# A change to a kernel

A Trainium2 kernel in Tile for eight cores. Each change is traced through the code before it is run; then its result is given, and at the end why.

## The inputs

From the reference program:

~~~python
D_MODEL = 1024
BATCH = 1
SEQ = 512
DEPTH = 1
D_MIX = D_MODEL
D_SSM = D_MIX // 2
SSM_GROUP = 16
N_SSM_GROUPS = D_SSM // SSM_GROUP
SSM_STATE = 64
D_ATTN = D_MIX - D_SSM
HEAD_DIM = 64
N_HEADS = D_ATTN // HEAD_DIM
N_KV_HEADS = 2
KV_REP = N_HEADS // N_KV_HEADS
D_KV = N_KV_HEADS * HEAD_DIM
D_IN = D_SSM + D_ATTN + 2 * D_KV
WINDOW = 128
BLOCK = WINDOW
ROPE_THETA = 500000.0
ROPE_DIM = HEAD_DIM // 4
D_FF = ((8 * D_MODEL // 3 + 255) // 256) * 256
RES_HALF = 0.5
EPS = 1e-6
NEG_INF = -1e30
DT_MIN = 1e-3
DT_MAX = 1e-1
kernel_name = "hymba_s5_swa_sink_macaron"
F32 = jnp.float32
~~~

The reference program's inputs, by name, type and shape, before any split over the cores:

~~~text
x: bfloat16 [1, 512, 1024]
ffn1_norm: bfloat16 [1, 1024]
ffn1_w_gate: bfloat16 [1, 1024, 2816]
ffn1_w_up: bfloat16 [1, 1024, 2816]
ffn1_w_down: bfloat16 [1, 2816, 1024]
mix_norm: bfloat16 [1, 1024]
w_in: bfloat16 [1, 1024, 1280]
ssm_A_re: bfloat16 [1, 32, 64]
ssm_A_im: bfloat16 [1, 32, 64]
ssm_log_dt: bfloat16 [1, 32]
ssm_B_re: bfloat16 [1, 32, 64, 16]
ssm_B_im: bfloat16 [1, 32, 64, 16]
ssm_C_re: bfloat16 [1, 32, 16, 64]
ssm_C_im: bfloat16 [1, 32, 16, 64]
ssm_D: bfloat16 [1, 512]
ssm_w_glu: bfloat16 [1, 512, 512]
ssm_b_glu: bfloat16 [1, 512]
attn_sinks: bfloat16 [1, 8]
ssm_out_norm: bfloat16 [1, 512]
attn_out_norm: bfloat16 [1, 512]
w_out: bfloat16 [1, 1024, 1024]
ffn2_norm: bfloat16 [1, 1024]
ffn2_w_gate: bfloat16 [1, 1024, 2816]
ffn2_w_up: bfloat16 [1, 1024, 2816]
ffn2_w_down: bfloat16 [1, 2816, 1024]
final_norm: bfloat16 [1024]
~~~

## The kernel

This version passes the check below. Parts that the changes do not touch are left out, as marked.

~~~python
import math
import numpy as np
import concourse.bass as bass
from concourse import mybir
from concourse.kernels.custom_comms.operand import DstId, remote_transfer
from concourse.libnrt import PhysicalAddress, get_dma_mask_from_physical, logical_to_physical_core_id
from concourse.masks import make_identity
AF = mybir.ActivationFunctionType
ALU = mybir.AluOpType
AX = mybir.AxisListType
BF = mybir.dt.bfloat16
F32 = mybir.dt.float32
HF = mybir.dt.float16
G8 = [list(range(8))]
ALL = ("core_a", "core_b", "hbm")
EPS = 1e-6
MAGIC = 12582912.0
def input_shard_spec():
    spec = {}
    for f in ("ffn1", "ffn2"):
        spec[f + "_w_gate"] = (None, None, ALL)
        spec[f + "_w_up"] = (None, None, ALL)
# ... lines 23 to 30 left out
NT = 9 + 9 + 64 + 64
# ... lines 32 to 35 left out
    nv = np.concatenate([n9, n9, n64, n64])[None, :].repeat(128, 0)
    ph = np.zeros((128, NT))
# ... lines 38 to 57 left out
        ang = pos[None, :] * inv[hd % 8][:, None]
# ... lines 59 to 68 left out
def _phys(arm, logical):
    return logical_to_physical_core_id(logical, arm.node_id_4, trn_type="TRN2")
def gather_send(cc, arm, slot, src, dst_of):
    rank = arm.logical % 8
    first = _phys(arm, arm.logical - rank)
    pa = PhysicalAddress.from_phys(first)
    cc.remote_dma_fused([remote_transfer(dst_ids=[DstId(rid=pa.rid, pnc=pa.pnc)],
                                         dma_engine_mask=get_dma_mask_from_physical(_phys(arm, arm.logical), first),
                                         remote_sem=cc.sems[slot].sem, src=src, dst=dst_of(rank))])
def gather_wait(cc, arm, slot, og):
    if arm.logical % 8 == 0:
        first = _phys(arm, arm.logical)
        total = sum(bin(get_dma_mask_from_physical(_phys(arm, arm.logical + r), first)).count("1") for r in range(8))
        cc.wait_inc(cc.sems[slot], total, acquire=[og])
def kernel(tc, ins, outs):
    nc = tc.nc
    with tc.sbuf_pool(name="sb", bufs=1) as sb, tc.psum_pool(name="ps", bufs=1) as ps:
        with tc.manual_schedule():
            _kernel(tc, nc, sb, ps, ins, outs[0])
def _kernel(tc, nc, sb, ps, ins, out):
    V, S, P, T = nc.vector, nc.scalar, nc.gpsimd, nc.tensor
    ctab = nc.inline_tensor(_const_tables(), name="ctab")
    ptab = nc.inline_tensor(_core_tables(), name="ptab")
    def st(shape, dt, name, tag=None):
        return sb.tile(shape, dt, name=name, tag=tag or name)
    NB = dict(A=2, B=2, C=2, D=1, E=1)
    def bank(tag, shape=(128, 512), dt=F32, name=None):
        return ps.tile(list(shape), dt, name=name or tag, tag=tag, bufs=NB[tag])
    ldt_b = st([128, 4], BF, "ldt_b")
    rowsA = st([16, 128], BF, "rowsA")
    S.dma_start(out=rowsA[0:4, :].rearrange("g (h s) -> g h s", h=2),
                in_=ins["ssm_A_re"][0].unsqueeze(1).to_broadcast([4, 2, 64]))
    S.dma_start(out=rowsA[4:8, :].rearrange("g (h s) -> g h s", h=2),
                in_=ins["ssm_A_im"][0].unsqueeze(1).to_broadcast([4, 2, 64]))
    S.dma_start(out=ldt_b[:], in_=ins["ssm_log_dt"][0:1, :].to_broadcast([128, 4]))
    P.dma_start(out=rowsA[8:16, :], in_=ins["ffn1_norm"][0].rearrange("(k p) -> k p", p=128))
    x_sb = st([128, 4, 1024], BF, "x_sb", tag="bigA")
    xv = ins["x"][0].rearrange("(p a) d -> p a d", a=4)
    for a in range(4):
        nc.sync.dma_start(out=x_sb[:, a, :], in_=xv[:, a, :])
    ct = st([128, 2 * NT + 201], F32, "ct")
    wg, wu, wd = {}, {}, {}
    def load_gu(f, k0, k1):
        if f not in wg:
            wg[f] = st([128, 8, 352], BF, f + "_wg")
            wu[f] = st([128, 8, 352], BF, f + "_wu")
        gv = ins[f + "_w_gate"][0].rearrange("(k p) n -> p k n", p=128)
        uv = ins[f + "_w_up"][0].rearrange("(k p) n -> p k n", p=128)
        for k in range(k0, k1, 2):
            nc.sync.dma_start(out=wg[f][:, k:k + 2, :], in_=gv[:, k:k + 2, :])
            nc.sync.dma_start(out=wu[f][:, k:k + 2, :], in_=uv[:, k:k + 2, :])
    def load_wd(f, gate=None):
        wd[f] = st([128, 3, 1024], BF, f + "_wd", tag="wd")
        if gate is not None:
            P.tensor_copy(wd[f][0:1, 0, 0:1], gate)
        dv = ins[f + "_w_down"][0]
        nc.sync.dma_start(out=wd[f][:, 0:2, :], in_=dv[0:256, :].rearrange("(m p) d -> p m d", p=128))
        nc.sync.dma_start(out=wd[f][0:96, 2, :], in_=dv[256:352, :])
    load_gu("ffn1", 0, 2)
    nc.sync.dma_start(out=ct[:], in_=ctab[:, :])
    load_gu("ffn1", 2, 8)
    rows = st([48, 128], BF, "rows")
    V.memset(rows[:], 0.0)
    nc.sync.dma_start(out=rows[0:8, :], in_=ins["mix_norm"][0].rearrange("(k p) -> k p", p=128))
    nc.sync.dma_start(out=rows[8:16, :], in_=ins["ffn2_norm"][0].rearrange("(k p) -> k p", p=128))
    nc.sync.dma_start(out=rows[16:24, :], in_=ins["final_norm"][:].rearrange("(k p) -> k p", p=128))
    nc.sync.dma_start(out=rows[24:28, :].rearrange("g (d c) -> g d c", c=16),
                in_=ins["ssm_out_norm"][0].rearrange("(d g c) -> g d c", g=4, c=16))
    nc.sync.dma_start(out=rows[28:32, :].rearrange("t (k h) -> t k h", h=64),
                in_=ins["attn_out_norm"][0].rearrange("(k t h) -> t k h", t=4, h=64))
    dD = ins["ssm_D"][0].rearrange("(g c) -> g c", c=16)
    nc.sync.dma_start(out=rows[32:36, :].rearrange("g (s c) -> g s c", c=16),
                in_=dD.unsqueeze(1).to_broadcast([4, 8, 16]))
    load_wd("ffn1")
    ident = st([128, 128], BF, "ident")
    make_identity(nc, ident[:])
    id16 = st([128, 128], HF, "id16")
    make_identity(nc, id16[:])
    ones = st([128, 128], BF, "ones")
    P.memset(ones[:], 1.0)
# ... lines 149 to 159 left out
        P.dma_start(out=crow[:, i, :].rearrange("r (h s) -> r h s", h=2),
                    in_=ins[n][0].rearrange("g c p -> (g c) p").unsqueeze(1).to_broadcast([64, 2, 64]))
    identf = st([128, 128], F32, "identf")
    P.tensor_copy(identf[:], ident[:])
    Qp = st([128, 4, 16, 16], HF, "Qp")
    P.memset(Qp[:, :, 0:7, :], 0.0)
    bbz = st([128, 4, 16], HF, "bbz")
    Gs = st([16, 4, 240], HF, "Gs")
    Tm = st([128, 4, 128], HF, "Tm")
    pid = nc.sync.partition_id()
    xo = st([64, 1024], BF, "xo")
    nc.sync.dma_start(out=xo[:], in_=ins["x"][0].rearrange("(j r) d -> r j d", r=8)[bass.ds(pid, 1), :, :].rearrange("o j d -> (o j) d"))
    w_in = st([128, 8, 1280], BF, "w_in", tag="bigB")
    wiv = ins["w_in"][0].rearrange("(k p) n -> p k n", p=128)
    for k in range(0, 8, 2):
        nc.sync.dma_start(out=w_in[:, k:k + 2, :], in_=wiv[:, k:k + 2, :])
    pt = st([128, 384], F32, "pt")
    nc.sync.dma_start(out=pt[:], in_=ptab[bass.ds(pid, 1), :, :].rearrange("o p f -> (o p) f"))
    skb = st([128, 8], BF, "skb")
    nc.sync.dma_start(out=skb[:], in_=ins["attn_sinks"][0:1, :].to_broadcast([128, 8]))
    bgl = st([4, 128], BF, "bgl")
    nc.sync.dma_start(out=bgl[:].rearrange("g (d c) -> g d c", c=16),
                      in_=ins["ssm_b_glu"][0].rearrange("(d g c) -> g d c", g=4, c=16))
    wgl = st([128, 4, 512], BF, "wgl")
# ... lines 184 to 187 left out
    for g in range(4):
        nc.sync.dma_start(out=wgl[:, g, :], in_=wglv[g])
    for g in range(2):
        nc.sync.dma_start(out=w_o[:, g, :], in_=wov[g])
    def t4(name, n=4):
        return st([128, n], F32, name)
    def bc_g(ap, n):
        return ap.unsqueeze(2).to_broadcast([128, 4, n])
    def bc_t(ap, n):
        return ap.unsqueeze(1).to_broadcast([128, 4, n])
    def bc_c(ap, n):
        return ap.unsqueeze(2).to_broadcast([128, n, 64])
    def bc_k(ap, n):
        return ap.unsqueeze(1).to_broadcast([128, n, 64])
    nv, ph = ct[:, 0:NT], ct[:, NT:2 * NT]
    sgn = ct[:, 2 * NT:2 * NT + 1]
    onesr = st([4, 4, 64], BF, "onesr")
    zer = st([128, 256], BF, "zer")
# ... lines 206 to 208 left out
    V.memset(Qbd[:], 0.0)
    V.tensor_scalar(onesr[:], ident[0:4, 0:4].unsqueeze(2).to_broadcast([4, 4, 64]), 2.0, None, op0=ALU.mult)
    for i in range(11):
        wm = bank("B", (128, 256), F32, "warm0")
        T.matmul(wm[:], zer[:, 0:128], zer[:], start=True, stop=True)
    xtp = [bank("CCDE"[i], (128, 2, 4, 128), BF, "xtp%d" % i) for i in range(4)]
    ptr = bank("A", (128, 16), BF, "ptr_g1")
    for a in range(4):
        for k in range(8):
            T.transpose(xtp[k // 2][:, k % 2, a, :], x_sb[:, a, k * 128:(k + 1) * 128], ident[:])
        if a == 0:
            for i in range(2):
                wm = bank("B", (128, 256), F32, "warm1")
                T.matmul(wm[:], zer[:, 0:128], zer[:], start=True, stop=True)
        if a == 1:
            T.transpose(ptr[:], rowsA[:], ident[0:16, 0:16])
        if a == 3:
            for i in range(4):
                wm = bank("B", (128, 256), F32, "warm2")
                T.matmul(wm[:], zer[:, 0:128], zer[:], start=True, stop=True)
    ss = st([128, 4], F32, "ss")
    junk = st([128, 1024], BF, "junk", tag="send0")
    junk2 = st([128, 1024], BF, "junk2", tag="send1")
    def sq_x(a):
        V.scalar_tensor_tensor(junk2[:], x_sb[:, a, :], 1.0, x_sb[:, a, :], op0=ALU.mult, op1=ALU.mult,
                               accum_out=ss[:, a:a + 1])
    sq_x(0)
    colsA = st([128, 16], F32, "colsA")
    V.tensor_copy(colsA[:], ptr[:])
    A_re, A_im, gain1 = colsA[:, 0:4], colsA[:, 4:8], colsA[:, 8:16]
    dtv = t4("dtv")
    S.activation(dtv[:], ldt_b[:], AF.Exp)
    for a in (1, 2):
        S.activation(junk[:], x_sb[:, a, :], AF.Square, accum_out=ss[:, a:a + 1])
    la, lb = t4("la"), t4("lb")
    V.tensor_mul(lb[:], A_im, dtv[:])
    V.tensor_mul(la[:], A_re, dtv[:])
    phi, rnd, tmpc = t4("phi"), t4("rnd"), t4("tmpc")
    rnd2 = t4("rnd2")
    ean = st([128, 4, 18], F32, "ean")
    V.tensor_scalar(phi[:], lb[:], 1.0 / (2 * math.pi), None, op0=ALU.mult)
    V.tensor_scalar(rnd[:], phi[:], MAGIC, None, op0=ALU.add)
    V.tensor_scalar(rnd[:], rnd[:], MAGIC, None, op0=ALU.subtract)
    V.tensor_sub(phi[:], phi[:], rnd[:])
    ang = st([128, 4, NT], F32, "ang")
    ang2 = st([128, 4, NT], F32, "ang2")
    hT = st([128, 8, 512], HF, "hT", tag="ogA")
    for k in range(8):
        o = hT[:, k, :].rearrange("p (h a j) -> p a j h", h=2, a=4)
        i = xtp[k // 2][:, k % 2, :, :].rearrange("p a (j h) -> p a j h", h=2)
        if k in (0, 1, 4, 5):
            V.tensor_scalar(o, i, gain1[:, k:k + 1], None, op0=ALU.mult)
        else:
            S.activation(o, i, AF.Copy, scale=gain1[:, k:k + 1])
    S.activation(junk[:], x_sb[:, 3, :], AF.Square, accum_out=ss[:, 3:4])
    V.tensor_mul(ean[:], bc_g(la[:], 18), bc_t(nv[:, 0:18], 18))
    S.activation(ean[:], ean[:], AF.Exp)
    S.preload_act_table_set("silu_and_others")
    V.tensor_scalar(tmpc[:], phi[:], 0.25, None, op0=ALU.add)
    V.tensor_scalar(rnd2[:], tmpc[:], MAGIC, None, op0=ALU.add)
    rs4 = st([128, 4], F32, "rs4")
    V.tensor_scalar(rnd2[:], rnd2[:], MAGIC, None, op0=ALU.subtract)
    V.tensor_scalar(rs4[:], ss[:], 1.0 / 1024, EPS, op0=ALU.mult, op1=ALU.add)
    P.tensor_tensor(rs4[:], rs4[:], neg_half[:], op=ALU.pow)
    V.tensor_sub(tmpc[:], tmpc[:], rnd2[:])
    V.tensor_mul(ang[:], bc_g(phi[:], NT), bc_t(nv, NT))
    V.tensor_add(ang[:], ang[:], bc_t(ph, NT))
    dgr = st([128, 4, 128], BF, "dgr")
    dgl = st([128, 4, 128], BF, "dgl")
    rsb = bank("D", name="rsb")
    rs4h = st([128, 4], BF, "rs4h")
    rs4l = st([128, 4], F32, "rs4l")
    V.tensor_copy(rs4h[:], rs4[:])
    V.tensor_scalar(ang2[:], ang[:], MAGIC, None, op0=ALU.add)
    V.tensor_sub(rs4l[:], rs4[:], rs4h[:])
    V.tensor_scalar(ang2[:], ang2[:], MAGIC, None, op0=ALU.subtract)
    V.tensor_sub(ang[:], ang[:], ang2[:])
    trg = st([128, 4, NT], F32, "trg")
    th, shb, sinb, cosb = t4("th"), t4("shb"), t4("sinb"), t4("cosb")
    S.activation(th[:], la[:], AF.Tanh, scale=0.5)
    S.activation(shb[:], phi[:], AF.Sin, scale=math.pi)
    S.activation(cosb[:], tmpc[:], AF.Sin, scale=2 * math.pi)
    S.activation(sinb[:], phi[:], AF.Sin, scale=2 * math.pi)
    for a in range(4):
        S.activation(dgr[:, a, :], ident[:], AF.Copy, scale=rs4[:, a:a + 1])
        S.activation(dgl[:, a, :], ident[:], AF.Copy, scale=rs4l[:, a:a + 1])
    S.activation(trg[:], ang[:], AF.Sin, scale=2 * math.pi)
    swp = st([128, 128], HF, "swp")
    V.tensor_copy(swp[:, 0:64], id16[:, 64:128])
    V.tensor_copy(swp[:, 64:128], id16[:, 0:64])
    rot = st([128, 128], HF, "rot")
    V.tensor_copy(rot[:], ct[:, 2 * NT + 1:2 * NT + 129])
    rho = st([128, 4, 64], F32, "rho")
    V.tensor_copy(rho[:], bc_g(ean[:, :, 8], 64))
    V.memset(rho[:, :, 0:1], 0.0)
    lam = st([128, 4, 18], F32, "lam")
    P.tensor_mul(lam[:], trg[:, :, 0:18], ean[:])
    L1, L2 = lam[:, :, 0:9], lam[:, :, 9:18]
    M1, M2 = trg[:, :, 18:82], trg[:, :, 82:146]
    e1 = ean[:, :, 1]
    tmp, em1, nr, ni, den, t5, zr, zi = (t4(n) for n in ("tmp", "em1", "nr", "ni", "den", "t5", "zr", "zi"))
    V.tensor_mul(den[:], A_re, A_re)
    V.tensor_mul(t5[:], A_im, A_im)
    V.scalar_tensor_tensor(em1[:], e1, 1.0, th[:], op0=ALU.add, op1=ALU.mult)
    V.tensor_mul(tmp[:], shb[:], shb[:])
    V.tensor_add(den[:], den[:], t5[:])
    V.tensor_mul(nr[:], em1[:], cosb[:])
    V.tensor_mul(ni[:], e1, sinb[:])
    V.reciprocal(den[:], den[:])
    V.scalar_tensor_tensor(nr[:], tmp[:], -2.0, nr[:], op0=ALU.mult, op1=ALU.add)
    V.tensor_mul(zr[:], nr[:], A_re)
    V.tensor_mul(t5[:], ni[:], A_im)
    V.tensor_mul(zi[:], ni[:], A_re)
    V.tensor_mul(tmp[:], nr[:], A_im)
    V.tensor_add(zr[:], zr[:], t5[:])
    V.tensor_sub(zi[:], zi[:], tmp[:])
# ... lines 325 to 329 left out
    Lr = st([128, 2, 4, 8], F32, "Lr")
    pin_s = st([128, 4, 8, 16], HF, "pin_s")
    pa, pb = st([128, 4, 8, 16], F32, "pa"), st([128, 4, 8, 16], F32, "pb")
    V.tensor_mul(bbr[:], Bre, bc_g(zr[:], 16))
    V.tensor_mul(tb[:], Bim, bc_g(zi[:], 16))
    V.tensor_mul(bbi[:], Bim, bc_g(zr[:], 16))
    V.tensor_mul(tb2[:], Bre, bc_g(zi[:], 16))
    V.tensor_sub(bbr[:], bbr[:], tb[:])
    V.tensor_add(bbi[:], bbi[:], tb2[:])
    rs_bc1 = st([128, 512], F32, "rs_bc1", tag="rsbc")
    prow = bank("E", (128, 192), BF, "prow")
    cols = st([128, 48], F32, "cols")
    cc_ri = st([128, 2, 4, 16], F32, "cc_ri")
    Cre, Cim = cc_ri[:, 0], cc_ri[:, 1]
# ... lines 344 to 346 left out
    def ffn1_mid():
        for a in range(4):
            T.matmul(rsb[:, a * 128:(a + 1) * 128], ones[:], dgr[:, a, :], start=True, stop=False)
            T.matmul(rsb[:, a * 128:(a + 1) * 128], ones[:], dgl[:, a, :], start=False, stop=True)
        S.copy(rs_bc1[:].rearrange("p (h a j) -> p a j h", h=2, a=4),
               rsb[:].rearrange("p (a j h) -> p a j h", a=4, h=2))
        T.transpose(prow[:, 0:48], rows[:], ident[0:48, 0:48])
        T.transpose(prow[:, 64:128], crow[:, 0, :], ident[0:64, 0:64])
        T.transpose(prow[:, 128:192], crow[:, 1, :], ident[0:64, 0:64])
        S.copy(cols[:], prow[:, 0:48])
        S.copy(cc_ri[:].rearrange("p i g c -> p (i g c)"), prow[:, 64:192])
        for t in range(8):
            S.copy(Lr[:, :, :, t], lam[:].rearrange("p g (i n) -> p i g n", i=2)[:, :, :, 7 - t])
        for g in range(4):
            P.tensor_mul(qa[:, g], bcl(L1[:, g, :], 9), bcb(Cre[:, g, :], 9))
            P.tensor_mul(qb[:, g], bcl(L2[:, g, :], 9), bcb(Cim[:, g, :], 9))
        P.tensor_add(qa[:], qa[:], qb[:])
        for g in range(4):
            P.tensor_mul(pa[:, g], bcl(Lr[:, 0, g, :], 8), bcb(bbr[:, g, :], 8))
            P.tensor_mul(pb[:, g], bcl(Lr[:, 1, g, :], 8), bcb(bbi[:, g, :], 8))
        P.tensor_add(pin_s[:], pa[:], pb[:])
    mws = (128, 128, 96)
    cut = ((0, 40), (40, 64))
    def part_of(ap, h):
        return ap.rearrange("p (s j) -> p s j", s=8)[:, :, cut[h][0]:cut[h][1]]
    def ffn_gu(f, hk, rs_bc, DT, mid, side, halves):
# ... lines 373 to 375 left out
        def mm(pp, w, m, k):
            T.matmul(pp[m][0:mws[m], :], w[:, k, m * 128:m * 128 + mws[m]], hk(k), start=(k == 0), stop=(k == 7))
# ... lines 378 to 383 left out
        for m in range(3):
# ... lines 385 to 391 left out
            for h in parts:
                shape = [128, 512] if h is None else [128, 8, cut[h][1] - cut[h][0]]
                v = (lambda ap: ap) if h is None else (lambda ap: part_of(ap, h))
                gs, us, ac = (st(shape, DT, "%s_%s%d%s" % (f, n, m, h or ""), tag="f%s%d%s" % (n, m, h or ""))
                              for n in ("gs", "us", "act"))
# ... lines 397 to 403 left out
            for h, gs, us, ac in zip(parts, gss, uss, acts):
                v = (lambda ap: ap) if h is None else (lambda ap: part_of(ap, h))
                V.tensor_mul(us[0:mw], v(pu[m][0:mw, :]), v(rs_bc[0:mw, :]))
            for gs, us, ac in zip(gss, uss, acts):
# ... lines 408 to 411 left out
    def ffn1_down(f, act, DT, fill):
# ... lines 413 to 415 left out
        with tc.collective(replica_groups=G8, shared_outs=[r[:] for r in recv], sems=4) as cc:
            pds = [bank("ABABCCAB"[dt], name="pd%d" % dt) for dt in range(4)]
            def down(dt, m):
                T.matmul(pds[dt][:], wd[f][0:mws[m], m, dt * 128:(dt + 1) * 128], act[m][0][0:mws[m], :],
                         start=(m == 0), stop=(m == 2))
            for dt in range(4):
                down(dt, 0)
                down(dt, 1)
            for pc, (a, b) in enumerate(pieces1):
                fill(pc, 0)
                for dt in range(a, b):
                    if dt >= 4:
# ... lines 428 to 430 left out
                    down(dt, 2)
                    o = send[pc][:, :, dt - a, :]
                    i = pds[dt][:].rearrange("p (s j) -> p s j", s=8)
                    if dt % 2 == 0:
                        V.tensor_scalar(o, i, 0.5, None, op0=ALU.mult)
                    else:
                        S.activation(o, i, AF.Copy, scale=0.5)
                fill(pc, 1)
                incs.append(cc.remote_dma_broadcast_einops(recv[pc][:].rearrange("p s a b -> p s (a b)"),
                                                           send[pc][:].rearrange("p s a b -> p s (a b)"),
                                                           remote_sem=cc.sems[pc], rearrange="R p S f -> S p R f"))
            for pc in range(4):
                cc.wait_inc(cc.sems[pc], incs[pc], acquire=[recv[pc][:]])
        return recv
    def reduce_piece(red, recv, pc):
        for r in range(8):
            T.matmul(red, ident[:], recv[pc][:, r, :, :], start=False, stop=(r == 7), skip_group_check=True)
    def load_ln_exp():
        S.preload_act_table_set("natural_log_exp_and_others")
    Q2 = st([128, 4, 8, 16], HF, "Q2")
    wpu = st([128, 8, 512], BF, "wpu", tag="ogB")
    mask = st([128, 2, 128], BF, "mask")
    sinkf, nsink = st([128, 1], F32, "sinkf"), st([128, 1], F32, "nsink")
    skj = st([128, 8], F32, "skj")
    rowsT = st([128, 2, 64], HF, "ropeT")
    def ffn1_after():
        for h in range(2):
            pG2 = bank("DE"[h], (16, 2, 240), F32, "pG2%d" % h)
            for g in range(2):
                T.matmul(pG2[:, g, :], bbz[:, 2 * h + g, :], Qp[:, 2 * h + g, 0:15, :].rearrange("p a c -> p (a c)"),
                         start=True, stop=True)
            V.tensor_copy(Gs[:, 2 * h:2 * h + 2, :], pG2[:])
        for b in range(8):
            nc.sync.dma_start(out=Tm[16 * b:16 * b + 16, :, :], in_=Gs[:, :, (7 - b) * 16:(7 - b) * 16 + 128])
        load_ln_exp()
    def wpu_copy(k):
        V.tensor_copy(wpu[:, k, :].rearrange("p (g d c) -> p g d c", g=4, c=16),
                      w_in[:, k, 0:512].rearrange("p (d g c) -> p g d c", g=4, c=16))
    dgD = st([128, 4, 128], BF, "dgD")
    def ffn1_side(m):
        if m == 0:
            V.tensor_copy(bbz[0:64], bbr[0:64])
            V.tensor_copy(bbz[64:128], bbi[64:128])
        else:
            S.activation(Qp[:, :, 7:16, :], qa[:], AF.Copy, scale=sgn)
    def ffn1_fill(pc, half):
        if half == 0:
            return
        if pc < 3:
            wpu_copy(2 * pc)
            wpu_copy(2 * pc + 1)
        if pc == 2:
            V.tensor_copy(rowsT[:].rearrange("p i j -> p (i j)"), pt[:, 0:128])
            S.copy(mask[:].rearrange("p a b -> p (a b)"), pt[:, 128:384])
            V.scalar_tensor_tensor(skj[:], skb[:], 1.0, ct[:, 2 * NT + 129:2 * NT + 137], op0=ALU.mult, op1=ALU.mult,
                                   accum_out=sinkf[:])
            V.tensor_scalar(nsink[:], sinkf[:], -1.0, None, op0=ALU.mult)
    act1 = ffn_gu("ffn1", lambda k: hT[:, k, :], rs_bc1, HF, ffn1_mid, ffn1_side, False)
    ffn1_after()
    recv1 = ffn1_down("ffn1", act1, HF, ffn1_fill)
    g_mix, g_f2, g_fin = cols[:, 0:8], cols[:, 8:16], cols[:, 16:24]
    g_out, Dcol = cols[:, 24:32], cols[:, 32:36]
    P.tensor_copy(w_o[0:1, 2, 0:1], recv1[3][0:1, 0, 0, 0:1])
    for g in range(2, 4):
        nc.sync.dma_start(out=w_o[:, g, :], in_=wov[g])
    cosT, sinT = rowsT[:, 0, :], rowsT[:, 1, :]
    reds = [bank("D", (128, 5, 64), F32, "red1a"), bank("E", (128, 2, 64), F32, "red1b")]
    def x_residual(red, k0, k1):
        for k in range(k0, k1):
            T.matmul(red[:, k - k0, :], xo[:, k * 128:(k + 1) * 128], ident[0:64, 0:64], start=(k == k0), stop=False,
                     skip_group_check=True)
    x_residual(reds[0], 0, 5)
    x_residual(reds[1], 5, 7)
    pint = bank("C", (128, 4, 2, 64), HF, "pint")
    for g in range(4):
        T.transpose(pint[:, g, :, :].rearrange("p i s -> p (i s)"), pin_s[:, g, :, :].rearrange("p t c -> p (t c)"), id16[:])
    Pin, Pinw = st([128, 4, 2, 64], HF, "Pin"), st([128, 4, 2, 64], HF, "Pinw")
    V.tensor_copy(Pin[:], pint[:])
    V.tensor_copy(Pinw[:, :, 0, :], pint[:, :, 1, :])
    V.tensor_copy(Pinw[:, :, 1, :], pint[:, :, 0, :])
    wpu_copy(6)
    wpu_copy(7)
    reduce_piece(reds[0][:, 0:2, :], recv1, 0)
    reduce_piece(reds[0][:, 2:5, :], recv1, 1)
    pq2 = bank("C", (128, 4, 8, 16), F32, "pq2")
    T.matmul(pq2[:], swp[:], Qp[:, :, 8:16, :], start=True, stop=True)
    S.copy(Q2[:], pq2[:])
    pu4 = bank("A", (128, 4, 64), F32, "pu4")
    pkv = bank("B", (128, 2, 64), F32, "pkv")
    pq4 = bank("A", (128, 4, 64), F32, "pq4")
    for pp in (pu4, pkv, pq4):
        T.matmul(pp[:].rearrange("p a b -> p (a b)"), ident[:], zer[:, 0:pp.shape[1] * 64], start=True, stop=False,
                 skip_group_check=True)
    reds.append(bank("C", (128, 1, 64), F32, "red1c"))
    x_residual(reds[2], 7, 8)
    reduce_piece(reds[1][:], recv1, 2)
    def rstd_fin(pss, div, e, name):
        r = st([128, 64], F32, name)
        S.activation(r[:], pss[:], AF.Ln, scale=1.0 / div, bias=epsc[:, e:e + 1])
        S.activation(r[:], r[:], AF.Exp, scale=-0.5)
        return r
    def sumsq(tag, sqs, n, name):
        pss = bank(tag, (128, 64), F32, name + "_p")
        for i in range(n):
            T.matmul(pss[:], ones[:], sqs[:, i, :], start=(i == 0), stop=(i == n - 1))
        return pss
    h1 = st([128, 8, 64], HF, "h1")
    sq1 = st([128, 8, 64], BF, "sq1")
    pss1 = bank("C", (128, 64), F32, "pss1")
    def proj_u(k0, k1):
        for k in range(k0, k1):
            for g in range(4):
                T.matmul(pu4[:, g, :], wpu[:, k, g * 128:(g + 1) * 128], h1[:, k, :],
                         start=False, stop=(k == 7), skip_group_check=True)
    def proj_ss(k0, k1):
        for k in range(k0, k1):
            T.matmul(pss1[:], ones[:], sq1[:, k, :], start=(k == 0), stop=(k == 7))
    x1T = st([128, 8, 64], F32, "x1T")
    cuts1 = ((0, 5), (5, 7), (7, 8))
    for i, (a, b) in enumerate(cuts1):
        if i == 2:
            reduce_piece(reds[2][:], recv1, 3)
        S.activation(sq1[:, a:b, :], reds[i][:], AF.Square)
        V.tensor_mul(h1[:, a:b, :], reds[i][:], bc_c(g_mix[:, a:b], b - a))
    proj_ss(0, 7)
    proj_u(0, 1)
    proj_ss(7, 8)
    proj_u(1, 8)
    rs1 = rstd_fin(pss1, 1024.0, 0, "rs1")
    for k in range(8):
        for g in range(2):
            T.matmul(pkv[:, g, :], w_in[:, k, 1024 + g * 128:1152 + g * 128], h1[:, k, :],
                     start=False, stop=(k == 7), skip_group_check=True)
    def proj_q(k0, k1):
      for k in range(k0, k1):
        for t in range(4):
            for kv in range(2):
                c0 = 512 + kv * 256 + t * 64
                T.matmul(pq4[64 * kv:64 * kv + 64, t, :], w_in[:, k, c0:c0 + 64], h1[:, k, :],
                         start=False, stop=(k == 7), skip_group_check=True)
    us = st([128, 4, 64], HF, "us")
    U = st([128, 4, 64], HF, "U")
    V.tensor_mul(us[:], pu4[:], bc_k(rs1[:], 4))
    kvs = st([128, 2, 64], HF, "kvs")
    kb, kc, ksn = (st([128, 64], HF, n) for n in ("kb", "kc", "ksn"))
    V.tensor_mul(kb[:], pkv[:, 0, :], rs1[:])
    V.tensor_mul(ksn[:], kb[:], sinT)
    V.tensor_mul(kc[:], kb[:], cosT)
    proj_q(0, 4)
    prk = bank("B", (128, 64), F32, "prk")
    T.matmul(prk[:], rot[:], ksn[:], start=True, stop=False)
    T.matmul(prk[:], id16[:], kc[:], start=False, stop=True)
    V.tensor_mul(kvs[:, 1, :], pkv[:, 1, :], rs1[:])
    V.tensor_copy(kvs[:, 0, :], prk[:])
    S.preload_act_table_set("exp_and_others")
    S.copy(x1T[:, 0:5, :], reds[0][:])
    qraw, qcs, qsn = (st([128, 4, 64], HF, n) for n in ("qraw", "qcs", "qsn"))
    rsqj = st([128, 4, 16], F32, "rsqj")
    rsq = t4("rsq")
    V.tensor_mul(rsqj[:].rearrange("p b j -> p (b j)"), rs1[:], ct[:, 2 * NT + 137:2 * NT + 201])
    V.tensor_reduce(rsq[:], rsqj[:], axis=AX.X, op=ALU.add)
    nrsq = t4("nrsq")
    for g in range(4):
        V.tensor_scalar(dgD[:, g, :], ident[:], cols[:, 32 + g:33 + g], None, op0=ALU.mult)
    V.tensor_scalar(nrsq[:], rsq[:], -1.0, None, op0=ALU.mult)
    kvT = st([128, 8, 2, 64], HF, "kvT")
    vperm = st([128, 4, 8, 16], HF, "vperm")
    wg["ffn2"] = st([128, 8, 352], BF, "ffn2_wg")
    wu["ffn2"] = st([128, 8, 352], BF, "ffn2_wu")
    with tc.collective(replica_groups=G8, shared_outs=[U[:], kvT[:]], sems=2) as cc:
        incu = cc.remote_dma_broadcast_einops(U[:].rearrange("p g j -> p (g j)"), us[:].rearrange("p g j -> p (g j)"),
                                              remote_sem=cc.sems[0], rearrange="R (S p) f -> S (R p) f")
        inck = cc.remote_dma_broadcast_einops(kvT[:].rearrange("p r a b -> p r (a b)"), kvs[:].rearrange("p a b -> p (a b)"),
                                              remote_sem=cc.sems[1], repeat="R p f -> S p R f")
        cc.wait_inc(cc.sems[0], incu, acquire=[U[:]])
        proj_q(4, 8)
        pS = bank("D", (128, 2, 4, 64), F32, "pS")
        for i, Px in enumerate((Pin, Pinw)):
            for g in range(4):
                T.matmul(pS[:, i, g, :], Px[:, g].rearrange("p i s -> p (i s)"), U[:, g, :], start=True, stop=True)
        S.copy(qraw[:], pq4[:])
        S.copy(x1T[:, 5:7, :], reds[1][:])
        S.copy(x1T[:, 7:8, :], reds[2][:])
        cc.wait_inc(cc.sems[1], inck, acquire=[kvT[:]])
    P.tensor_mul(qcs[:], qraw[:], bc_k(cosT, 4))
    P.tensor_copy(w_o[0:1, 4, 0:1], kvT[0:1, 0, 0, 0:1])
    for k in range(2):
        nc.sync.dma_start(out=w_o[64 * k:64 * k + 64, 4:8, :], in_=woa[k])
    P.tensor_copy(vperm[:], kvT[:, :, 1, :].rearrange("p r (b j) -> p b r j", b=4))
    wgp = st([128, 4, 4, 128], BF, "wgp")
    for k in range(4):
        P.tensor_copy(wgp[:, k].rearrange("p g (d c) -> p g d c", c=16),
                      wgl[:, k, :].rearrange("p (d g c) -> p g d c", g=4, c=16))
    m1, m2 = st([128, 4, 64], F32, "m1"), st([128, 4, 64], F32, "m2")
    V.tensor_mul(m1[:], pS[:, 0], M1)
    V.tensor_mul(m2[:], pS[:, 1], M2)
    V.tensor_mul(qsn[:], qraw[:], bc_k(sinT, 4))
    V.tensor_add(m1[:], m1[:], m2[:])
    prq = bank("C", (128, 4, 64), F32, "prq")
    T.matmul(prq[:].rearrange("p t j -> p (t j)"), rot[:], qsn[:].rearrange("p t j -> p (t j)"), start=True, stop=False)
    T.matmul(prq[:].rearrange("p t j -> p (t j)"), id16[:], qcs[:].rearrange("p t j -> p (t j)"), start=False, stop=True)
    for kv in range(2):
        sl = slice(64 * kv, 64 * kv + 64)
        S.copy(Qbd[sl, :, 64 * kv:64 * kv + 64].rearrange("p b (t q) -> p b t q", t=4),
               prq[sl].rearrange("p t (b q) -> p b t q", b=4))
    z = st([128, 4, 64], F32, "z")
    V.tensor_tensor_scan(z[:].rearrange("p g k -> p (g k)"), rho[:].rearrange("p g k -> p (g k)"),
                         m1[:].rearrange("p g k -> p (g k)"), 0.0, op0=ALU.mult, op1=ALU.add)
    w1, w2 = st([128, 4, 64], HF, "w1"), st([128, 4, 64], HF, "w2")
    V.tensor_mul(w1[:], z[:], M1)
# ... lines 641 to 644 left out
    for b in range(4):
        if b == 2:
            for g in range(4):
                T.matmul(pY[:, g, :], Tm[:, g, :], U[:, g, :], start=True, stop=False)
                T.matmul(pY[:, g, :], dgD[:, g, :], U[:, g, :], start=False, stop=False)
                T.matmul(pY[:, g, 1:64], Qp[:, g, 8:16, :].rearrange("p a c -> p (a c)"), w1[:, g, 0:63], start=False, stop=False)
                T.matmul(pY[:, g, 1:64], Q2[:, g].rearrange("p a c -> p (a c)"), w2[:, g, 0:63], start=False, stop=True)
        if b == 0:
            km = kvT[:, :, 0, 0:16]
            mk = mask[:, 1, :]
            o = reg[0][:].rearrange("p (r j) -> p r j", j=16)
        else:
            km = kvT[:, :, 0, 16 * (b - 1):16 * (b + 1)].rearrange("p r (k j) -> p k r j", k=2)
            mk = mask[:].rearrange("p a b -> p (a b)")
            o = reg[b][:].rearrange("p (k r j) -> p k r j", k=2, j=16)
        T.matmul(reg[b][:], ident[:], mk, start=True, stop=False)
        T.matmul(o, Qbd[:, b, :], km, start=False, stop=True)
    yt = st([128, 4, 64], F32, "yt")
# ... lines 663 to 666 left out
    def max1(b):
        V.reduce_max(mx[:, b:b + 1], reg[b][:], axis=AX.X)
        V.scalar_tensor_tensor(ngm[:, b:b + 1], mx[:, b:b + 1], nrsq[:, b:b + 1], nsink[:], op0=ALU.mult, op1=ALU.min)
    def exps(b):
        S.activation(prob[b][:], reg[b][:], AF.Exp, scale=rsq[:, b:b + 1], bias=ngm[:, b:b + 1], accum_out=rsum[:, b:b + 1])
    def norms(b):
        V.tensor_add(rsum[:, b:b + 2], rsum[:, b:b + 2], esk[:, b:b + 2])
        V.reciprocal(rsum[:, b:b + 2], rsum[:, b:b + 2])
        for i in (b, b + 1):
            V.tensor_scalar(prob[i][:], prob[i][:], rsum[:, i:i + 1], None, op0=ALU.mult)
    pV = bank("C", (128, 4, 128), HF, "pV")
    for b in range(4):
        T.transpose(pV[:, b, :], vperm[:, b].rearrange("p r j -> p (r j)"), id16[:])
    vt = st([128, 4, 128], HF, "vt")
    cuts = ((0, 2), (2, 4), (4, 8))
    pX = [bank("DCC"[i], (128, b - a, 64), F32, "pX%d" % i) for i, (a, b) in enumerate(cuts)]
    def pxs(dt):
        i = min(dt // 2, 2)
        return pX[i][:, dt - cuts[i][0], :]
    for i in (0, 1):
        T.matmul(pX[i][:], identf[:], x1T[:, cuts[i][0]:cuts[i][1], :], start=True, stop=False, skip_group_check=True)
    max1(0)
    max1(1)
    S.activation(yt[:], pY[:], AF.Square)
    V.tensor_scalar(yt[:], yt[:], 0.044715, 1.0, op0=ALU.mult, op1=ALU.add)
    V.tensor_mul(yt[:], yt[:], pY[:])
    exps(0)
    exps(1)
    S.activation(yt[:], yt[:], AF.Tanh, scale=math.sqrt(2.0 / math.pi))
    S.activation(esk[:, 0:2], ngm[:, 0:2], AF.Exp, bias=sinkf[:])
    S.copy(vt[:], pV[:])
    max1(2)
    V.scalar_tensor_tensor(yg[:], yt[:], 1.0, pY[:], op0=ALU.add, op1=ALU.mult)
    max1(3)
    norms(0)
# ... lines 702 to 712 left out
    OG = ("ogA", "ogB", "bigB", "w_o")
    og = [[st([b - a, 8, 512], BF, "og%d%d" % (h, i), tag=OG[2 * h + i]) for i in range(2)] for h, (a, b) in enumerate(cut)]
    pPT = [bank("A", (128, 3, 128), HF, "pPTa"), bank("E", (128, 4, 128), HF, "pPTb")]
    PT = st([128, 7, 128], HF, "PT")
    chunks = [(0, 0, 0), (1, 0, 0), (1, 1, 1), (2, 0, 1), (2, 1, 2), (3, 0, 2), (3, 1, 3)]
    def prob_t(lo, hi):
        for i in range(lo, hi):
            b, c, _ = chunks[i]
            T.transpose(pPT[0][:, i, :] if i < 3 else pPT[1][:, i - 3, :], prob[b][:, c * 128:(c + 1) * 128], id16[:])
    T.matmul(pX[2][:], identf[:], x1T[:, 4:8, :], start=True, stop=False, skip_group_check=True)
    prob_t(0, 3)
    V.tensor_copy(PT[:, 0:3], pPT[0][:])
    pO = bank("A", (128, 4, 64), F32, "pO")
    warm = bank("A", name="warm")
    def spin(n):
        for i in range(n):
            T.matmul(warm[:], ident[:], Gw[:, i % 2], start=True, stop=True)
    pG = bank("B", (128, 4, 64), F32, "pG")
    T.matmul(pG[:], bgl[:], onesr[:], start=True, stop=False, skip_group_check=True)
# ... lines 732 to 736 left out
    def attend(lo, hi):
        for i in range(lo, hi):
            b, c, kb2 = chunks[i]
            for kv in range(2):
                sl = slice(64 * kv, 64 * kv + 64)
                T.matmul(pO[sl, b, :], vt[:, kb2, sl], PT[:, i, sl], start=(b == 0 or c == 0), stop=(b == 0 or c == 1))
    attend(0, 3)
    spin(2)
    S.activation(tg[:], pG[:], AF.Tanh, scale=0.25)
    load_ln_exp()
    zz = st([128, 4, 64], HF, "zz")
    sqz = st([128, 4, 64], BF, "sqz")
    V.scalar_tensor_tensor(zz[:], tg[:], 1.0, yr[:], op0=ALU.add, op1=ALU.mult)
    yn = st([128, 8, 64], HF, "yn")
    V.tensor_mul(sqz[:], zz[:], zz[:])
# ... lines 752 to 757 left out
    sqa = st([128, 4, 64], BF, "sqa")
    S.activation(sqa[:], pO[:], AF.Square)
    V.tensor_mul(yn[:, 4:8, :].rearrange("p t (b q) -> p t b q", b=4), pO[:].rearrange("p b (t q) -> p t b q", t=4),
                 g_out[:, 4:8].unsqueeze(2).unsqueeze(3).to_broadcast([128, 4, 4, 16]))
    rsa_p = bank("E", (128, 4, 16), F32, "rsa_p")
    rsa = st([128, 64], F32, "rsa")
    def attention_rms():
        for t in range(4):
            T.matmul(rsa_p[:], ones[:], sqa[:].rearrange("p b (t q) -> p t b q", t=4)[:, t], start=(t == 0), stop=(t == 3))
        S.activation(rsa[:], rsa_p[:].rearrange("p b q -> p (b q)"), AF.Ln, scale=1.0 / 512, bias=epsc[:, 0:1])
        S.activation(rsa[:], rsa[:], AF.Exp, scale=-0.5)
        V.tensor_mul(yn[:, 4:8, :], yn[:, 4:8, :], bc_k(rsa[:], 4))
# ... lines 770 to 812 left out
    ov = out[0].rearrange("(j r) d -> j r d", r=8)
    def reduce_part(red, pc):
        for r in range(8):
            T.matmul(red, ident[:], recv[pc][:, r, :, :], start=False, stop=(r == 7), skip_group_check=True)
    def x3_piece(h, k0, k1, red):
        S.activation(sq3[h][:, k0:k1, :], red, AF.Square)
        V.tensor_copy(x3[h][:, k0:k1, :], red)
    def sum3(h):
        p3 = bank("E", (nj[h], 1), F32, "p3%d" % h)
        for k in range(8):
            T.matmul(p3[:], sq3[h][:, k, :], ones[:, 0:1], start=(k == 0), stop=(k == 7))
        return p3
    def pf_part(h, tags):
        pf = [bank(tags[i], (nj[h], 512), F32, "pf%d%d" % (h, i)) for i in range(2)]
        for k in range(8):
            T.matmul(pf[k // 4][:, (k % 4) * 128:(k % 4 + 1) * 128], x3[h][:, k, :], dfin[:, k, :], start=True, stop=True)
        return pf
    def ob_part(h, p3, pf):
        S.activation(r3[h][:], p3[:], AF.Ln, scale=1.0 / 1024, bias=epsc[0:nj[h], 0:1])
        S.activation(r3[h][:], r3[h][:], AF.Exp, scale=-0.5)
        V.tensor_scalar(ob[h][0][:], pf[0][:], r3[h][:], None, op0=ALU.mult)
        S.activation(ob[h][1][:], pf[1][:], AF.Copy, scale=r3[h][:])
    with tc.collective(replica_groups=G8, shared_outs=[*(r[:] for r in recv), *(o[:] for oo in og for o in oo)], sems=8) as cc:
        incs = []
        def down(o, dt, h, ms):
            for m in ms:
                if m < 2:
                    mv = part_of(act2[m][0][0:mws[m], :], h)
                else:
                    mv = act2[m][h][0:mws[m]]
                T.matmul(o, wd["ffn2"][0:mws[m], m, dt * 128:(dt + 1) * 128], mv, start=(m == 0), stop=(m == 2))
        def evac(eng, o, i):
            if eng == 0:
                V.tensor_scalar(o, i, 0.5, None, op0=ALU.mult)
            else:
                S.activation(o, i, AF.Copy, scale=0.5)
        def store(h):
            for arm in tc.SwitchCoreId([mybir.EngineType.Pool], n=128):
                for i in range(2):
                    gather_wait(cc, arm, 4 + 2 * h + i, og[h][i][:])
            with tc.If(pid == 0):
                for i in range(2):
                    nc.sync.dma_start(out=ov[cut[h][0]:cut[h][1], :, 512 * i:512 * i + 512], in_=og[h][i][:])
        def ship(pc):
            incs.append(cc.remote_dma_broadcast_einops(recv[pc][:].rearrange("p s a b -> p s (a b)"),
                                                       send[pc][:].rearrange("p s a b -> p s (a b)"),
                                                       remote_sem=cc.sems[pc], rearrange="R p S f -> S p R f"))
# ... lines 860 to 885 left out
        for pc in range(1, 4):
            cc.wait_inc(cc.sems[pc], incs[pc], acquire=[recv[pc][:]])
        reduce_part(redh0[:, 4:8, :], 1)
        redh1 = [bank("AB"[i], (128, 4, 24), F32, "redh1%d" % i) for i in range(2)]
# ... lines 890 to 911 left out
~~~

## The check

Each version is built for the chip and then run in the instruction-level simulator with its race detector on. The run must end, and the outputs must be finite and agree with the reference within bounds. A version can fail by a data race, a semaphore race, a deadlock, NaN or inf, wrong values, a read of memory that it has not written, or a refusal by the build. The simulator fills memory that was never written with NaN and refuses most reads of bytes that still belong to an earlier tile. Tile gives a tile its slot at its first write; tiles of one tag take their slots in the order in which the code first writes them, while other ready work may be reordered; a deadlock over slots is found when the kernel is built. The race detector takes semaphore waits and drains, with what follows from them, as order. Queue order serves between TensorE's matmuls and transposes, except in the row-tile case below; on another engine it does not order a compute instruction's write after an earlier compute instruction's read, whatever the distance. It also counts as data races, when nothing orders them, two engines on one PSUM bank and 32-partition quadrant, reads included; two matmuls from different row tiles of one tiling mode into one bank and quadrant; and two Pool instructions in which different Q7 cores both read or both write the same 16 partitions, the cores being counted from each operand's start partition. A wait on an engine's compute instruction covers its earlier compute instructions. Most reads of SBUF or PSUM bytes last written under another tensor's name are refused, padding included.

## Change 1, to the kernel above

~~~diff
--- before.py
+++ after.py
@@ -233,56 +233,59 @@
         V.scalar_tensor_tensor(junk2[:], x_sb[:, a, :], 1.0, x_sb[:, a, :], op0=ALU.mult, op1=ALU.mult,
                                accum_out=ss[:, a:a + 1])
     sq_x(0)
+    sq_x(1)
     colsA = st([128, 16], F32, "colsA")
     V.tensor_copy(colsA[:], ptr[:])
     A_re, A_im, gain1 = colsA[:, 0:4], colsA[:, 4:8], colsA[:, 8:16]
     dtv = t4("dtv")
     S.activation(dtv[:], ldt_b[:], AF.Exp)
-    for a in (1, 2):
-        S.activation(junk[:], x_sb[:, a, :], AF.Square, accum_out=ss[:, a:a + 1])
+    S.activation(junk[:], x_sb[:, 2, :], AF.Square, accum_out=ss[:, 2:3])
     la, lb = t4("la"), t4("lb")
-    V.tensor_mul(lb[:], A_im, dtv[:])
-    V.tensor_mul(la[:], A_re, dtv[:])
     phi, rnd, tmpc = t4("phi"), t4("rnd"), t4("tmpc")
     rnd2 = t4("rnd2")
     ean = st([128, 4, 18], F32, "ean")
-    V.tensor_scalar(phi[:], lb[:], 1.0 / (2 * math.pi), None, op0=ALU.mult)
-    V.tensor_scalar(rnd[:], phi[:], MAGIC, None, op0=ALU.add)
-    V.tensor_scalar(rnd[:], rnd[:], MAGIC, None, op0=ALU.subtract)
-    V.tensor_sub(phi[:], phi[:], rnd[:])
     ang = st([128, 4, NT], F32, "ang")
     ang2 = st([128, 4, NT], F32, "ang2")
     hT = st([128, 8, 512], HF, "hT", tag="ogA")
-    for k in range(8):
+    def h_evac(eng, k):
         o = hT[:, k, :].rearrange("p (h a j) -> p a j h", h=2, a=4)
         i = xtp[k // 2][:, k % 2, :, :].rearrange("p a (j h) -> p a j h", h=2)
-        if k in (0, 1, 4, 5):
+        if eng is V:
             V.tensor_scalar(o, i, gain1[:, k:k + 1], None, op0=ALU.mult)
         else:
             S.activation(o, i, AF.Copy, scale=gain1[:, k:k + 1])
+    h_evac(V, 0)
+    h_evac(S, 2)
+    h_evac(V, 1)
+    h_evac(S, 3)
+    V.tensor_mul(lb[:], A_im, dtv[:])
+    V.tensor_mul(la[:], A_re, dtv[:])
+    V.tensor_scalar(phi[:], lb[:], 1.0 / (2 * math.pi), None, op0=ALU.mult)
+    V.tensor_mul(ean[:], bc_g(la[:], 18), bc_t(nv[:, 0:18], 18))
+    V.tensor_scalar(rnd[:], phi[:], MAGIC, None, op0=ALU.add)
+    V.tensor_scalar(rnd[:], rnd[:], MAGIC, None, op0=ALU.subtract)
     S.activation(junk[:], x_sb[:, 3, :], AF.Square, accum_out=ss[:, 3:4])
-    V.tensor_mul(ean[:], bc_g(la[:], 18), bc_t(nv[:, 0:18], 18))
     S.activation(ean[:], ean[:], AF.Exp)
     S.preload_act_table_set("silu_and_others")
+    V.tensor_sub(phi[:], phi[:], rnd[:])
+    rs4 = st([128, 4], F32, "rs4")
     V.tensor_scalar(tmpc[:], phi[:], 0.25, None, op0=ALU.add)
-    V.tensor_scalar(rnd2[:], tmpc[:], MAGIC, None, op0=ALU.add)
-    rs4 = st([128, 4], F32, "rs4")
-    V.tensor_scalar(rnd2[:], rnd2[:], MAGIC, None, op0=ALU.subtract)
     V.tensor_scalar(rs4[:], ss[:], 1.0 / 1024, EPS, op0=ALU.mult, op1=ALU.add)
     P.tensor_tensor(rs4[:], rs4[:], neg_half[:], op=ALU.pow)
+    V.tensor_scalar(rnd2[:], tmpc[:], MAGIC, None, op0=ALU.add)
+    h_evac(V, 4)
+    V.tensor_scalar(rnd2[:], rnd2[:], MAGIC, None, op0=ALU.subtract)
+    h_evac(V, 5)
     V.tensor_sub(tmpc[:], tmpc[:], rnd2[:])
-    V.tensor_mul(ang[:], bc_g(phi[:], NT), bc_t(nv, NT))
-    V.tensor_add(ang[:], ang[:], bc_t(ph, NT))
+    P.tensor_mul(ang[:], bc_g(phi[:], NT), bc_t(nv, NT))
+    P.tensor_add(ang[:], ang[:], bc_t(ph, NT))
     dgr = st([128, 4, 128], BF, "dgr")
     dgl = st([128, 4, 128], BF, "dgl")
     rsb = bank("D", name="rsb")
     rs4h = st([128, 4], BF, "rs4h")
     rs4l = st([128, 4], F32, "rs4l")
     V.tensor_copy(rs4h[:], rs4[:])
-    V.tensor_scalar(ang2[:], ang[:], MAGIC, None, op0=ALU.add)
     V.tensor_sub(rs4l[:], rs4[:], rs4h[:])
-    V.tensor_scalar(ang2[:], ang2[:], MAGIC, None, op0=ALU.subtract)
-    V.tensor_sub(ang[:], ang[:], ang2[:])
     trg = st([128, 4, NT], F32, "trg")
     th, shb, sinb, cosb = t4("th"), t4("shb"), t4("sinb"), t4("cosb")
     S.activation(th[:], la[:], AF.Tanh, scale=0.5)
@@ -291,7 +294,12 @@
     S.activation(sinb[:], phi[:], AF.Sin, scale=2 * math.pi)
     for a in range(4):
         S.activation(dgr[:, a, :], ident[:], AF.Copy, scale=rs4[:, a:a + 1])
-        S.activation(dgl[:, a, :], ident[:], AF.Copy, scale=rs4l[:, a:a + 1])
+        V.tensor_scalar(dgl[:, a, :], ident[:], rs4l[:, a:a + 1], None, op0=ALU.mult)
+    h_evac(S, 6)
+    h_evac(S, 7)
+    V.tensor_scalar(ang2[:], ang[:], MAGIC, None, op0=ALU.add)
+    V.tensor_scalar(ang2[:], ang2[:], MAGIC, None, op0=ALU.subtract)
+    V.tensor_sub(ang[:], ang[:], ang2[:])
     S.activation(trg[:], ang[:], AF.Sin, scale=2 * math.pi)
     swp = st([128, 128], HF, "swp")
     V.tensor_copy(swp[:, 0:64], id16[:, 64:128])
@@ -460,8 +468,6 @@
                 T.matmul(pG2[:, g, :], bbz[:, 2 * h + g, :], Qp[:, 2 * h + g, 0:15, :].rearrange("p a c -> p (a c)"),
                          start=True, stop=True)
             V.tensor_copy(Gs[:, 2 * h:2 * h + 2, :], pG2[:])
-        for b in range(8):
-            nc.sync.dma_start(out=Tm[16 * b:16 * b + 16, :, :], in_=Gs[:, :, (7 - b) * 16:(7 - b) * 16 + 128])
         load_ln_exp()
     def wpu_copy(k):
         V.tensor_copy(wpu[:, k, :].rearrange("p (g d c) -> p g d c", g=4, c=16),
@@ -476,7 +482,7 @@
     def ffn1_fill(pc, half):
         if half == 0:
             return
-        if pc < 3:
+        if pc < 4:
             wpu_copy(2 * pc)
             wpu_copy(2 * pc + 1)
         if pc == 2:
@@ -493,6 +499,10 @@
     P.tensor_copy(w_o[0:1, 2, 0:1], recv1[3][0:1, 0, 0, 0:1])
     for g in range(2, 4):
         nc.sync.dma_start(out=w_o[:, g, :], in_=wov[g])
+    for b in range(8):
+        nc.sync.dma_start(out=Tm[16 * b:16 * b + 16, :, :], in_=Gs[:, :, (7 - b) * 16:(7 - b) * 16 + 128])
+    for g in range(4):
+        P.tensor_scalar(dgD[:, g, :], ident[:], cols[:, 32 + g:33 + g], None, op0=ALU.mult)
     cosT, sinT = rowsT[:, 0, :], rowsT[:, 1, :]
     reds = [bank("D", (128, 5, 64), F32, "red1a"), bank("E", (128, 2, 64), F32, "red1b")]
     def x_residual(red, k0, k1):
@@ -501,20 +511,8 @@
                      skip_group_check=True)
     x_residual(reds[0], 0, 5)
     x_residual(reds[1], 5, 7)
-    pint = bank("C", (128, 4, 2, 64), HF, "pint")
-    for g in range(4):
-        T.transpose(pint[:, g, :, :].rearrange("p i s -> p (i s)"), pin_s[:, g, :, :].rearrange("p t c -> p (t c)"), id16[:])
-    Pin, Pinw = st([128, 4, 2, 64], HF, "Pin"), st([128, 4, 2, 64], HF, "Pinw")
-    V.tensor_copy(Pin[:], pint[:])
-    V.tensor_copy(Pinw[:, :, 0, :], pint[:, :, 1, :])
-    V.tensor_copy(Pinw[:, :, 1, :], pint[:, :, 0, :])
-    wpu_copy(6)
-    wpu_copy(7)
     reduce_piece(reds[0][:, 0:2, :], recv1, 0)
     reduce_piece(reds[0][:, 2:5, :], recv1, 1)
-    pq2 = bank("C", (128, 4, 8, 16), F32, "pq2")
-    T.matmul(pq2[:], swp[:], Qp[:, :, 8:16, :], start=True, stop=True)
-    S.copy(Q2[:], pq2[:])
     pu4 = bank("A", (128, 4, 64), F32, "pu4")
     pkv = bank("B", (128, 2, 64), F32, "pkv")
     pq4 = bank("A", (128, 4, 64), F32, "pq4")
@@ -523,7 +521,6 @@
                  skip_group_check=True)
     reds.append(bank("C", (128, 1, 64), F32, "red1c"))
     x_residual(reds[2], 7, 8)
-    reduce_piece(reds[1][:], recv1, 2)
     def rstd_fin(pss, div, e, name):
         r = st([128, 64], F32, name)
         S.activation(r[:], pss[:], AF.Ln, scale=1.0 / div, bias=epsc[:, e:e + 1])
@@ -548,14 +545,17 @@
     x1T = st([128, 8, 64], F32, "x1T")
     cuts1 = ((0, 5), (5, 7), (7, 8))
     for i, (a, b) in enumerate(cuts1):
+        if i == 1:
+            reduce_piece(reds[1][:], recv1, 2)
         if i == 2:
+            proj_u(0, 1)
             reduce_piece(reds[2][:], recv1, 3)
         S.activation(sq1[:, a:b, :], reds[i][:], AF.Square)
         V.tensor_mul(h1[:, a:b, :], reds[i][:], bc_c(g_mix[:, a:b], b - a))
     proj_ss(0, 7)
-    proj_u(0, 1)
+    proj_u(1, 2)
     proj_ss(7, 8)
-    proj_u(1, 8)
+    proj_u(2, 8)
     rs1 = rstd_fin(pss1, 1024.0, 0, "rs1")
     for k in range(8):
         for g in range(2):
@@ -568,6 +568,12 @@
                 c0 = 512 + kv * 256 + t * 64
                 T.matmul(pq4[64 * kv:64 * kv + 64, t, :], w_in[:, k, c0:c0 + 64], h1[:, k, :],
                          start=False, stop=(k == 7), skip_group_check=True)
+    S.copy(x1T[:, 7:8, :], reds[2][:])
+    pint = bank("C", (128, 4, 2, 64), HF, "pint")
+    for g in range(4):
+        T.transpose(pint[:, g, :, :].rearrange("p i s -> p (i s)"), pin_s[:, g, :, :].rearrange("p t c -> p (t c)"), id16[:])
+    pq2 = bank("C", (128, 4, 8, 16), F32, "pq2")
+    T.matmul(pq2[:], swp[:], Qp[:, :, 8:16, :], start=True, stop=True)
     us = st([128, 4, 64], HF, "us")
     U = st([128, 4, 64], HF, "U")
     V.tensor_mul(us[:], pu4[:], bc_k(rs1[:], 4))
@@ -582,6 +588,10 @@
     T.matmul(prk[:], id16[:], kc[:], start=False, stop=True)
     V.tensor_mul(kvs[:, 1, :], pkv[:, 1, :], rs1[:])
     V.tensor_copy(kvs[:, 0, :], prk[:])
+    Pin, Pinw = st([128, 4, 2, 64], HF, "Pin"), st([128, 4, 2, 64], HF, "Pinw")
+    V.tensor_copy(Pin[:], pint[:])
+    V.tensor_copy(Pinw[:, :, 0, :], pint[:, :, 1, :])
+    V.tensor_copy(Pinw[:, :, 1, :], pint[:, :, 0, :])
     S.preload_act_table_set("exp_and_others")
     S.copy(x1T[:, 0:5, :], reds[0][:])
     qraw, qcs, qsn = (st([128, 4, 64], HF, n) for n in ("qraw", "qcs", "qsn"))
@@ -590,8 +600,6 @@
     V.tensor_mul(rsqj[:].rearrange("p b j -> p (b j)"), rs1[:], ct[:, 2 * NT + 137:2 * NT + 201])
     V.tensor_reduce(rsq[:], rsqj[:], axis=AX.X, op=ALU.add)
     nrsq = t4("nrsq")
-    for g in range(4):
-        V.tensor_scalar(dgD[:, g, :], ident[:], cols[:, 32 + g:33 + g], None, op0=ALU.mult)
     V.tensor_scalar(nrsq[:], rsq[:], -1.0, None, op0=ALU.mult)
     kvT = st([128, 8, 2, 64], HF, "kvT")
     vperm = st([128, 4, 8, 16], HF, "vperm")
@@ -610,7 +618,7 @@
                 T.matmul(pS[:, i, g, :], Px[:, g].rearrange("p i s -> p (i s)"), U[:, g, :], start=True, stop=True)
         S.copy(qraw[:], pq4[:])
         S.copy(x1T[:, 5:7, :], reds[1][:])
-        S.copy(x1T[:, 7:8, :], reds[2][:])
+        S.copy(Q2[:], pq2[:])
         cc.wait_inc(cc.sems[1], inck, acquire=[kvT[:]])
     P.tensor_mul(qcs[:], qraw[:], bc_k(cosT, 4))
     P.tensor_copy(w_o[0:1, 4, 0:1], kvT[0:1, 0, 0, 0:1])
~~~

### Trace

1. The diff, hunk by hunk.
 - Front: `sq_x(1)` on Vector replaces the Scalar square of `a = 1` (`junk2`, `ss[:, 1:2]`). The evacuation loop becomes `h_evac`, spread out (`xtp0..3`: banks C, C, D, E; `hT`). The `lb`, `la`, `phi`, `ean` and `rnd2` chain is reordered, and `ang` is built on Pool.
 - `dgl` moves to Vector; `h_evac(S, 6)`, `h_evac(S, 7)` and the `ang2` rounding follow it.
 - The eight `Tm` DMAs leave `ffn1_after` and go after the `w_o` loads.
 - `wpu_copy(6)` and `wpu_copy(7)` go into `ffn1_fill` at `pc == 3`.
 - `dgD` moves to Pool.
 - `pint` and `pq2` (tag C) move behind `rs1`; the Pin copies and `S.copy(Q2...)` move later.
 - `reduce_piece(reds[1][:], recv1, 2)` and `proj_u(0, 1)` enter the `cuts1` loop. `S.copy(x1T[:, 7:8, :], reds[2][:])` moves earlier.

2. Statistics. Does every column of `ss` get written before `rs4`? Columns 0 and 1 come from `sq_x`, 2 from the Scalar square after `dtv`, and 3 from `S.activation(junk[:], x_sb[:, 3, :]...)`. All four precede `V.tensor_scalar(rs4[:], ss[:]...)` in the code, so Tile gives Vector a wait on Scalar. `junk2` is never read, and both of its writes are by Vector. The set is complete.

3. Does the evacuation cover all of `hT`? The calls are V0, S2, V1, S3, V4, V5, S6, S7: each k from 0 to 7 once. Both operands keep their views, and `gain1` comes from `colsA`, written before the first call. `xtp[0]` and `xtp[2]` are read by Vector only, `xtp[1]` and `xtp[3]` by Scalar only. Since k // 2 picks the bank, no two engines read one bank.

4. Can the late reads of D and E make a cycle? `rsb` (D, one buffer) is first written in `ffn1_mid` and needs `xtp2` released by V4 and V5. `prow` (E) needs S6 and S7. On Scalar these two stand behind `ean` Exp, th/shb/cosb/sinb and the `dgr` copies. Those need `la`, `phi`, `tmpc` and `rs4`, all from Vector or Pool instructions that wait on no matmul after the transposes. `trg`, which waits for Pool's `ang`, comes after S7. The interior of `ffn_gu` is partly left out; the printed matmuls need only `hk(k)`, weights and banks, and C is released even earlier by V0, S2, V1 and S3. No cycle follows.

5. Are the phase values the same? The order is `lb`, `la`, `phi = lb/2pi`, `rnd = phi + MAGIC`, `rnd - MAGIC`, then `phi - rnd`. `tmpc = phi + 0.25` follows the reduced `phi`; `rnd2` adds and subtracts MAGIC in two instructions with V4 between, then `tmpc - rnd2`. `ean` takes `la` after its write. Pool's `ang` reads `phi` after `V.tensor_sub(phi...)`. The in-place writes of `phi` and `tmpc` on Vector depend, through `rnd` or `rnd2`, on the instruction that read the old value, so the read-before-write order rests on a real dependency. The values agree.

6. Is `ang` legal on Pool? Operands are `phi`, `ct` views and `ang`, fp32 in SBUF, all starting at partition 0 over 128 partitions. The Trainium skill page "GPSIMD Engine Reference" states that core k serves its own 16 partitions, so the multiply and the in-place add meet on the same core. `V.tensor_scalar(ang2[:], ang[:]...)` reads across engines through a Tile dependency. Pool's earlier `pow` precedes it and does not need `ang`, so Scalar's `dgr` is not blocked by it.

7. Activation tables: `ean` Exp still precedes `preload_act_table_set("silu_and_others")`. Between them stand only Square and Copy forms, and S6 and S7 are Copy among the `dgr` Copies. The Trainium skill page "ScalarE: Activation LUTs" says cheap functions such as copy are filler in every set. `dgl` on Vector takes fp32 `rs4l` as a `[128, 1]` pointer with bf16 `ident`: legal, all in SBUF.

8. `Tm`: does anything read it, or overwrite `Gs`, before the moved DMAs? The first reader is `T.matmul(pY[:, g, :], Tm[:, g, :]...)` at b == 2, much later. `Gs` has a tag of its own and is written only in `ffn1_after`. On the sync queue the DMAs stand behind the two `w_o` loads, which wait on the Pool touch that reads `recv1[3]`. That completes with the first collective, whose printed parts need no `Tm`. Closed by `recv1 = ffn1_down(...)` standing before them.

9. `wpu`: `pc` runs over `pieces1`. `sems=4` and `for pc in range(4)` fix four pieces, so k = 0,1; 2,3; 4,5; 6,7 are copied, while `w_in` still sits in `bigB`. `proj_u(0, 1)` starts after the collective, so all eight slices precede it.

10. `dgD` on Pool: `ident` bf16, `cols` fp32 pointer, output bf16, all in SBUF at partition 0. `cols` was filled by `S.copy(cols[:], prow[:, 0:48])` in `ffn1_mid`. No PSUM operand appears, and the first reader is again pY.

11. Bank C, two slots, in first-write order. `red1c` takes one at `x_residual(reds[2], 7, 8)`, and `pss1` the other at `proj_ss(0, 7)`. `pint` needs one back: `red1c` is last read by the moved `S.copy(x1T[:, 7:8, :], reds[2][:])`, written just before `pint`. `pq2` needs the other: `pss1` is last read by Ln in `rstd_fin`, which is earlier still. Does Scalar wait on anything behind the transposes there? Ln needs only `proj_ss(7, 8)`; the copy needs `reduce_piece(reds[2][:], recv1, 3)`. Both precede on TensorE.

12. Then `prq` needs a slot: the `pint` slot is freed by the three Vector copies, which come after `V.tensor_copy(kvs[:, 0, :], prk[:])`. `prk` waits on TensorE work after `pint` and `pq2` but not on `prq`. `pS` waits for Pin, and `prq` follows it. `pq2` is freed by `S.copy(Q2[:], pq2[:])` before `pV`; pY, its consumer, comes after that copy. Had the old place of the 7:8 copy, after `pS`, been kept, `pint` would have waited on a Scalar copy behind `qraw`; the move removes that.

13. Accumulation: `pu4` is opened by the zero matmul with `start=True`, so `proj_u(0, 1)`, `(1, 2)` and `(2, 8)` add k = 0 to 7 once each, stopping at 7. `h1[:, 0]` is ready from i = 0. `reds[1]` gets `x_residual`, then piece 2 at i = 1 before its Square; `reds[2]` gets piece 3 at i = 2. Each group owns its bank, so no other `start=True` clears its bits.

14. Forecast. The riskiest new access is `pint` taking a C slot, with C fully occupied by `red1c` and `pss1`; it is closed by the `S.copy(x1T[:, 7:8, :], reds[2][:])` now in front of it. The move of `ang` to Pool comes next and is closed by equal partitions together with Tile's dependencies. No step reached a failure, so a pass is expected, with the left-out interiors as residual doubt.

Verdict before the run: it passes the check (chance of passing: 87 in 100).

### Result

The version passed the check.

## Why change 1 passed

A near version deadlocked:

~~~text
concourse.bass_interp.DeadlockException: Deadlock detected!
Tile pq2_743 (needed by I-744, InstMatmult from kernel.py::575) is waiting for a slot of tag 'C' of pool 'ps' (bufs=2); all of that tag's slots are held by pint_738, red1c_651.
If the tiles on a line above must be live at the same time, raise bufs= for their tag or give some of them another tag.
Core 0, ins I-755, InstMatmult from kernel.py::569 deadlocked waiting for instruction I-744, InstMatmult from kernel.py::575 to start in instruction I-755
Core 0, ins I-756, InstMatmult from kernel.py::569 deadlocked waiting for instruction I-755, InstMatmult from kernel.py::569 to start in instruction I-756
[cut]
~~~

From that version to this one:

~~~diff
--- before.py
+++ after.py
@@ -569,4 +569,5 @@
                 T.matmul(pq4[64 * kv:64 * kv + 64, t, :], w_in[:, k, c0:c0 + 64], h1[:, k, :],
                          start=False, stop=(k == 7), skip_group_check=True)
+    S.copy(x1T[:, 7:8, :], reds[2][:])
     pint = bank("C", (128, 4, 2, 64), HF, "pint")
     for g in range(4):
@@ -618,5 +619,4 @@
         S.copy(qraw[:], pq4[:])
         S.copy(x1T[:, 5:7, :], reds[1][:])
-        S.copy(x1T[:, 7:8, :], reds[2][:])
         S.copy(Q2[:], pq2[:])
         cc.wait_inc(cc.sems[1], inck, acquire=[kvT[:]])
~~~

Tag C has two slots (`NB = dict(A=2, B=2, C=2, D=1, E=1)`), and in this stretch four tiles are first written in the order `red1c`, `pss1`, `pint`, `pq2`. Here `pint` and `pq2` need both earlier tiles released, since the Vector copies that read `pint` stand behind the copy of `prk`, whose matmuls follow the one into `pq2` on TensorE.

`pss1` is last read by the Ln in `rstd_fin`, ahead of `pint`. `red1c` is last read by `S.copy(x1T[:, 7:8, :], reds[2][:])`, and this version writes that copy directly before `pint`.

In the near version the copy stood after `S.copy(qraw[:], pq4[:])`. The message says `pq2` waits for a slot while "all of that tag's slots are held by pint_738, red1c_651": `pint` had taken the slot of `pss1`, and `red1c` was still held. The matmul into `pq2` stood on TensorE ahead of the `proj_q` matmuls; the message shows I-755 waiting for I-744. The copy that would release `red1c` stood on Scalar behind `S.copy(qraw[:], pq4[:])`, which needs those matmuls. The end of the cycle is cut from the message, so this last link is likely, read from the code.

The deciding rule comes from the message and the code: a tile keeps its slot until its last use, and a first write waits for a free slot and, under `tc.manual_schedule()`, holds up what is written after it on its engine.

On a chip. No chip run of this version is shown, and a pass in the simulator leaves that open.

The trace in hindsight. Steps 11 and 12 decided it: they name the copy that releases `red1c`. Step 12 is false in one detail: with the copy in its old place, "`pint` would have waited on a Scalar copy behind `qraw`". The message shows `pint` already holding a slot, the one `pss1` left; `pq2` waited. Step 11 likewise pairs `pint` with `red1c` and `pq2` with `pss1`; the message gives `pint` the `pss1` slot. Step 14 repeats it: the copy frees the slot of `red1c`, and the tile that waited for it was `pq2`, not `pint`. Step 7 is false in a detail that changed nothing: no Square or Copy stands between the `ean` Exp and `S.preload_act_table_set("silu_and_others")`, which are adjacent; those forms stand before the Exp. The cycle through `qraw` itself was found. Step 4 rested on `ffn_gu`, partly left out, and step 9's piece bounds on `ffn1_down`; the pass settles both for the simulator.

To carry over. When PSUM tiles of one tag are moved later, list them in first-write order against `bufs`, and check that each last reader that must free a slot does not queue behind work that follows the waiting write on TensorE.
